# Score matmul order in the stick-breaking prompt phase; reordered key/query copies on GpSimd and a new split of the softmax work in the dilated prompt phase

A Trainium2 kernel in raw Bass, reviewed for correctness before it was run.

## The reference

~~~python
import math
import jax, jax.numpy as jnp
from jax import lax
import numpy as np
D_MODEL = 1024
BATCH = 1
SEQ = 2048
DEPTH = 1
DEC_BATCH = 8
DEC_SEQ = 4
PAST_LEN = 8192
PAGE_SIZE = 128
HEAD_DIM = 64
MIX_WIDTH = D_MODEL
N_HEADS_SB = (MIX_WIDTH // HEAD_DIM) // 2
N_HEADS_DIL = MIX_WIDTH // HEAD_DIM - N_HEADS_SB
W_SB = N_HEADS_SB * HEAD_DIM
W_DIL = N_HEADS_DIL * HEAD_DIM
DILATIONS = ((128, 1), (512, 4), (2048, 16))
W_MAX = max(w for w, _ in DILATIONS)
ROT_DIM = HEAD_DIM // 4
ROPE_THETA = 500000.0
Q_BLOCK = 128
PLE_DIM = 256
SB_BIAS_INIT = -8.0
EPS = 1e-6
kernel_name = "hymba_stickbreak_dilated_decoder_step"
def _rmsnorm(x, g):
    xf = x.astype(jnp.float32)
    out = xf * lax.rsqrt(jnp.mean(xf * xf, axis=-1, keepdims=True) + EPS)
    return (out * g.astype(jnp.float32)).astype(x.dtype)
def _rope(x, pos):
    half = ROT_DIM // 2
    inv = jnp.power(ROPE_THETA, -(jnp.arange(half, dtype=jnp.float32) * 2.0 / ROT_DIM))
    ang = pos.astype(jnp.float32)[:, None] * inv[None, :]
    cos = jnp.cos(ang)[:, None, :]
    sin = jnp.sin(ang)[:, None, :]
    xf = x.astype(jnp.float32)
    x1 = xf[..., :half]
    x2 = xf[..., half:ROT_DIM]
    out = jnp.concatenate([x1 * cos - x2 * sin, x2 * cos + x1 * sin, xf[..., ROT_DIM:]], axis=-1)
    return out.astype(x.dtype)
def _heads(t):
    return t.reshape(t.shape[:-1] + (-1, HEAD_DIM))
def _project(x, attn_norm, w_in):
    h = _rmsnorm(x, attn_norm)
    proj = jnp.einsum('bsd,de->bse', h, w_in)
    q_sb, k_sb, v_sb, z_sb, q_dl, k_dl, v_dl, z_dl = jnp.split(proj, 8, axis=-1)
    return (_heads(q_sb), _heads(k_sb), _heads(v_sb), z_sb,
            _heads(q_dl), _heads(k_dl), _heads(v_dl), z_dl)
def _stick_breaking(q, k, v, q_pos, k_pos, bias):
    z = jnp.einsum('bqhd,bkhd->bhqk', q, k).astype(jnp.float32) / math.sqrt(HEAD_DIM)
    z = z + bias.astype(jnp.float32)[None, :, None, None]
    mask = (k_pos[None, :] < q_pos[:, None])[None, None]
    log_1m = jnp.where(mask, jax.nn.log_sigmoid(-z), 0.0)
    rest = lax.cumsum(log_1m, axis=3, reverse=True) - log_1m
    a = jnp.where(mask, jnp.exp(jax.nn.log_sigmoid(z) + rest), 0.0)
    return jnp.einsum('bhqk,bkhd->bqhd', a.astype(v.dtype), v)
def _stick_breaking_prompt(q, k, v, bias):
    b, s, h, dh = q.shape
    nb = s // Q_BLOCK
    qb = q.reshape(b, nb, Q_BLOCK, h, dh).transpose(1, 0, 2, 3, 4)
    qpos = jnp.arange(s, dtype=jnp.int32).reshape(nb, Q_BLOCK)
    kpos = jnp.arange(s, dtype=jnp.int32)
    out = lax.map(lambda a: _stick_breaking(a[0], k, v, a[1], kpos, bias), (qb, qpos))
    return out.transpose(1, 0, 2, 3, 4).reshape(b, s, h, dh)
def _dilated_prompt(q, k, v, window, dil):
    b, s, h, dh = q.shape
    n_keys = window // dil
    blk = n_keys
    L = s // dil
    nb = -(-L // blk)
    pad = nb * blk - L
    def sub(t):
        t = t.reshape(b, L, dil, h, dh).transpose(0, 2, 1, 3, 4)
        t = jnp.pad(t, ((0, 0), (0, 0), (0, pad), (0, 0), (0, 0)))
        return t.reshape(b, dil, nb, blk, h, dh)
    def band(t):
        prev = jnp.pad(t, ((0, 0), (0, 0), (1, 0), (0, 0), (0, 0), (0, 0)))[:, :, :-1]
        return jnp.concatenate([prev, t], axis=3)
    qs = sub(q)
    kb = band(sub(k))
    vb = band(sub(v))
    sc = jnp.einsum('bgnqhd,bgnkhd->bgnhqk', qs, kb).astype(jnp.float32) / math.sqrt(HEAD_DIM)
    i = jnp.arange(blk)[:, None]
    j = jnp.arange(2 * blk)[None, :]
    dist = blk + i - j
    in_win = (dist >= 0) & (dist <= n_keys)
    mask = in_win[None] & ((jnp.arange(nb)[:, None, None] > 0) | (j[None] >= blk))
    sc = jnp.where(mask[None, None, :, None], sc, -jnp.inf)
    m = jnp.max(sc, axis=-1, keepdims=True)
    pw = jnp.exp(sc - m)
    l = jnp.sum(pw, axis=-1, keepdims=True)
    o = jnp.einsum('bgnhqk,bgnkhd->bgnqhd', (pw / l).astype(v.dtype), vb)
    lse = (m + jnp.log(l))[..., 0]
    o = o.reshape(b, dil, nb * blk, h, dh)[:, :, :L].transpose(0, 2, 1, 3, 4).reshape(b, s, h, dh)
    lse = lse.transpose(0, 1, 2, 4, 3).reshape(b, dil, nb * blk, h)[:, :, :L]
    lse = lse.transpose(0, 2, 1, 3).reshape(b, s, h)
    return o, lse
def _dilated_sample(q, k_all, v_all, window, dil, n_buf):
    n_keys = window // dil
    t = q.shape[1]
    idx = n_buf + jnp.arange(t)[:, None] - dil * jnp.arange(n_keys + 1)[None, :]
    valid = idx >= 0
    idx = jnp.maximum(idx, 0)
    kg = k_all[:, idx]
    vg = v_all[:, idx]
    sc = jnp.einsum('bqhd,bqjhd->bhqj', q, kg).astype(jnp.float32) / math.sqrt(HEAD_DIM)
    sc = jnp.where(valid[None, None], sc, -jnp.inf)
    m = jnp.max(sc, axis=-1, keepdims=True)
    pw = jnp.exp(sc - m)
    l = jnp.sum(pw, axis=-1, keepdims=True)
    o = jnp.einsum('bhqj,bqjhd->bqhd', (pw / l).astype(v_all.dtype), vg)
    lse = (m + jnp.log(l))[..., 0].transpose(0, 2, 1)
    return o, lse
def _combine(outs, lses):
    w = jax.nn.softmax(jnp.stack(lses, axis=0), axis=0)
    o = jnp.sum(w[..., None] * jnp.stack(outs, axis=0).astype(jnp.float32), axis=0)
    return o.astype(outs[0].dtype)
def _qk_norm_rope(q, k, pos, q_norm, k_norm):
    return _rope(_rmsnorm(q, q_norm), pos), _rope(_rmsnorm(k, k_norm), pos)
def _merge(x, o_sb, z_sb, o_dl, z_dl, p, out_norm_sb, out_norm_dil, w_out, w_ple, w_ple_gate):
    b, s = x.shape[0], x.shape[1]
    y_sb = _rmsnorm(o_sb.reshape(b, s, W_SB), out_norm_sb) * jax.nn.silu(z_sb)
    y_dl = _rmsnorm(o_dl.reshape(b, s, W_DIL), out_norm_dil) * jax.nn.silu(z_dl)
    x = x + jnp.einsum('bse,ed->bsd', jnp.concatenate([y_sb, y_dl], axis=-1), w_out)
    gate = jax.nn.sigmoid(jnp.einsum('bsd,de->bse', x, w_ple_gate))
    return x + gate * jnp.einsum('bsp,pd->bsd', p, w_ple)
def setup_inputs(seed: int = 0) -> dict:
    key = jax.random.key(seed)
    ks = jax.random.split(key, 24)
    f32 = jnp.float32
    n_pages = PAST_LEN // PAGE_SIZE
    n_used = DEC_BATCH * n_pages
    n_phys = n_used + max(1, n_used // 4)
    n_buf = min(W_MAX, PAST_LEN)
    nrm = lambda k, shp, sc=1.0: jax.random.normal(k, shp, f32) * sc
    page_table = jax.random.permutation(ks[0], n_phys)[:n_used].reshape(DEC_BATCH, n_pages).astype(jnp.int32)
    return {
        "x_prompt": nrm(ks[1], (BATCH, SEQ, D_MODEL)),
        "x_sample": nrm(ks[2], (DEC_BATCH, DEC_SEQ, D_MODEL)),
        "cache_k_sb": nrm(ks[3], (DEPTH, n_phys, PAGE_SIZE, N_HEADS_SB, HEAD_DIM)),
        "cache_v_sb": nrm(ks[4], (DEPTH, n_phys, PAGE_SIZE, N_HEADS_SB, HEAD_DIM)),
        "cache_k_win": nrm(ks[5], (DEPTH, DEC_BATCH, n_buf, N_HEADS_DIL, HEAD_DIM)),
        "cache_v_win": nrm(ks[6], (DEPTH, DEC_BATCH, n_buf, N_HEADS_DIL, HEAD_DIM)),
        "page_table": page_table,
        "p_prompt": nrm(ks[7], (DEPTH, BATCH, SEQ, PLE_DIM)),
        "p_sample": nrm(ks[8], (DEPTH, DEC_BATCH, DEC_SEQ, PLE_DIM)),
        "attn_norm": 1.0 + nrm(ks[9], (DEPTH, D_MODEL), 0.02),
        "w_in": nrm(ks[10], (DEPTH, D_MODEL, 4 * MIX_WIDTH), D_MODEL ** -0.5),
        "sb_bias": SB_BIAS_INIT + nrm(ks[18], (DEPTH, N_HEADS_SB), 0.1),
        "q_norm_dil": 1.0 + nrm(ks[11], (DEPTH, HEAD_DIM), 0.02),
        "k_norm_dil": 1.0 + nrm(ks[12], (DEPTH, HEAD_DIM), 0.02),
        "out_norm_sb": 1.0 + nrm(ks[13], (DEPTH, W_SB), 0.02),
        "out_norm_dil": 1.0 + nrm(ks[14], (DEPTH, W_DIL), 0.02),
        "w_out": nrm(ks[15], (DEPTH, MIX_WIDTH, D_MODEL), MIX_WIDTH ** -0.5),
        "w_ple": nrm(ks[16], (DEPTH, PLE_DIM, D_MODEL), PLE_DIM ** -0.5),
        "w_ple_gate": nrm(ks[17], (DEPTH, D_MODEL, D_MODEL), D_MODEL ** -0.5),
    }
def reference(x_prompt, x_sample, cache_k_sb, cache_v_sb, cache_k_win, cache_v_win, page_table,
              p_prompt, p_sample, attn_norm, w_in, sb_bias, q_norm_dil, k_norm_dil, out_norm_sb,
              out_norm_dil, w_out, w_ple, w_ple_gate):
    seq = x_prompt.shape[1]
    dec_b, dec_s = x_sample.shape[0], x_sample.shape[1]
    n_pages = page_table.shape[1]
    past = n_pages * cache_k_sb.shape[2]
    pos_p = jnp.arange(seq, dtype=jnp.int32)
    pos_s = past + jnp.arange(dec_s, dtype=jnp.int32)
    kpos_s = jnp.arange(past + dec_s, dtype=jnp.int32)
    wp = min(W_MAX, seq)
    xp, xs = x_prompt, x_sample
    ksb_p, vsb_p, ksb_s, vsb_s = [], [], [], []
    kw_p, vw_p, kw_s, vw_s = [], [], [], []
    for i in range(DEPTH):
        qa, ka, va, za, qb, kb, vb, zb = _project(xp, attn_norm[i], w_in[i])
        o_sb = _stick_breaking_prompt(qa, ka, va, sb_bias[i])
        qb, kb = _qk_norm_rope(qb, kb, pos_p, q_norm_dil[i], k_norm_dil[i])
        outs, lses = [], []
        for (win, dil) in DILATIONS:
            o, l = _dilated_prompt(qb, kb, vb, win, dil)
            outs.append(o)
            lses.append(l)
        o_dl = _combine(outs, lses)
        xp = _merge(xp, o_sb, za, o_dl, zb, p_prompt[i], out_norm_sb[i], out_norm_dil[i],
                    w_out[i], w_ple[i], w_ple_gate[i])
        ksb_p.append(ka)
        vsb_p.append(va)
        kw_p.append(kb[:, seq - wp:])
        vw_p.append(vb[:, seq - wp:])
        qa, ka, va, za, qb, kb, vb, zb = _project(xs, attn_norm[i], w_in[i])
        k_past = cache_k_sb[i][page_table].reshape(dec_b, past, N_HEADS_SB, HEAD_DIM)
        v_past = cache_v_sb[i][page_table].reshape(dec_b, past, N_HEADS_SB, HEAD_DIM)
        k_all = jnp.concatenate([k_past.astype(ka.dtype), ka], axis=1)
        v_all = jnp.concatenate([v_past.astype(va.dtype), va], axis=1)
        o_sb = _stick_breaking(qa, k_all, v_all, pos_s, kpos_s, sb_bias[i])
        qb, kb = _qk_norm_rope(qb, kb, pos_s, q_norm_dil[i], k_norm_dil[i])
        n_buf = cache_k_win.shape[2]
        kw_all = jnp.concatenate([cache_k_win[i].astype(kb.dtype), kb], axis=1)
        vw_all = jnp.concatenate([cache_v_win[i].astype(vb.dtype), vb], axis=1)
        outs, lses = [], []
        for (win, dil) in DILATIONS:
            o, l = _dilated_sample(qb, kw_all, vw_all, win, dil, n_buf)
            outs.append(o)
            lses.append(l)
        o_dl = _combine(outs, lses)
        xs = _merge(xs, o_sb, za, o_dl, zb, p_sample[i], out_norm_sb[i], out_norm_dil[i],
                    w_out[i], w_ple[i], w_ple_gate[i])
        ksb_s.append(ka)
        vsb_s.append(va)
        kw_s.append(kw_all[:, dec_s:])
        vw_s.append(vw_all[:, dec_s:])
    return (xp, xs,
            jnp.stack(ksb_p), jnp.stack(vsb_p), jnp.stack(ksb_s), jnp.stack(vsb_s),
            jnp.stack(kw_p), jnp.stack(vw_p), jnp.stack(kw_s), jnp.stack(vw_s))
_drawn_inputs = setup_inputs
def setup_inputs(seed=0):
    import zlib
    import numpy as np
    out = dict(_drawn_inputs(seed))
    spreads = {}
    factors = {'attn_norm': 2.82,
     'q_norm_dil': 8.0,
     'k_norm_dil': 3.121,
     'out_norm_sb': 8.0,
     'out_norm_dil': 8.0}
    for name, (base, spread) in spreads.items():
        noise = np.random.default_rng([zlib.crc32(name.encode()), seed]).standard_normal(out[name].shape)
        drawn = base * np.exp(spread * noise) if base else spread * noise
        out[name] = __import__('jax').numpy.asarray(drawn.astype(out[name].dtype))
    for name, factor in factors.items():
        out[name] = (out[name] * factor).astype(out[name].dtype)
    return out
~~~

## The kernel before

This version passed the check below.

Parts that the change does not touch are left out, as marked.

~~~python
import math
import concourse.bass as bass
from concourse import mybir
from contextlib import ExitStack
F32 = mybir.dt.float32
F32R = mybir.dt.float32r
I32 = mybir.dt.int32
ALU = mybir.AluOpType
ACT = mybir.ActivationFunctionType
AX = mybir.AxisListType
P = 128
D = 1024
SEQ = 2048
DEC_B, DEC_S = 8, 4
NS = DEC_B * DEC_S
H, DH = 8, 64
W = H * DH
PAIRS = H // 2
PAGE, PAGES = 128, 64
WIN = 2048
PLE = 256
EPS = 1e-6
TILES = SEQ // P
KC = D // P
ROT = DH // 4
NEG = -2.0 ** 126
BIG = 2.0 ** 60
LN_EXP_SET = 6
class Mem:
# ... lines 30 to 36 left out
    def sb(self, name, shape, dt=F32):
        return self.ctx.enter_context(self.nc.sbuf_tensor(f"{self.tag}_{name}", shape, dt))
    def ps(self, name, shape):
        return self.ctx.enter_context(self.nc.psum_tensor(f"{self.tag}_{name}", shape, F32))
    def sem(self, name):
        self.used.append(self.nc.alloc_semaphore(name=f"{self.tag}_{name}"))
# ... lines 43 to 58 left out
TICK = [None]
# ... lines 60 to 79 left out
def project(nc, t, half, held, ahead_loaded, pair_loaded):
    mixer_b = half == 1
    GROUPS = 4
    C0 = half * GROUPS * W
    C1 = GROUPS * W
    QK_STEPS = 6
    ctx = ExitStack()
    with ctx:
# ... lines 88 to 149 left out
        HALF_WIN = (WIN - DEC_S) // 2
        PARTS = 3
        AHEAD = 4 if mixer_b else 0
# ... lines 153 to 432 left out
def stick_breaking_prompt(nc, t, held, pair_loaded, dil_qk_loaded):
    QT = 512 // P
    NQ = TILES // QT
    STEPS = []
# ... lines 437 to 439 left out
    NP = len(STEPS)
    G = NP * PAIRS
    NALL = NQ * PAIRS
    EARLY = 2
    PIECES = 3
    ZS = 3
    LINEAR = 30.0
# ... lines 447 to 482 left out
    with ctx:
# ... lines 484 to 507 left out
        E = m.sb("E", [P, 3, 512])
        LE = m.sb("LE", [P, 2, 512])
        acc = m.sb("acc", [P, 2, 512])
        o_out = m.sb("o_out", [P, 2, TILES, P])
        Z = m.ps("Z", [P, ZS, 2, 512])
        total = m.ps("total", [P, 512])
        L = m.ps("L", [P, 512])
# ... lines 515 to 541 left out
        def wait_free(eng, g):
            if g < ZS:
                if g > 0:
                    eng.wait_ge(turn_lo, g)
                return
            eng.wait_ge(a_done, g - ZS + 1)
        def wait_split_read(eng, g):
            if step(g)[2] == 0:
                eng.wait_ge(sum_done, 2 * g + 2)
            else:
                eng.wait_ge(total_done, totals_to(g))
        @block.sync
        def _(sp):
            sp.dma_start(ident[:, :], t["ident"][:, :]).then_inc(ident_loaded, 16)
            sp.dma_start(suffix[:, :, :], t["suffix"].rearrange("a p c -> p a c")).then_inc(consts, 16)
            sp.dma_start(bias[:, :], t["sb_bias"][0:1, :].to_broadcast([P, H])).then_inc(consts, 16)
            for n, tiles in enumerate((slice(0, QT), slice(QT, TILES))):
                sp.dma_start(v_all[:, tiles, :], v_rows[:, tiles, :]).then_inc(v_loaded[n], 16)
            for n in range(NALL):
                if n + NQ < NALL:
# ... lines 562 to 571 left out
            for Q in range(NQ):
                sp.wait_ge(o_copied, NQ * (PAIRS - 1) + Q + 1)
                tiles = slice(QT * Q, QT * Q + QT)
                sp.dma_start(o_rows[:, tiles, (PAIRS - 1) * P:PAIRS * P],
                             o_out[:, (PAIRS - 1) % 2, tiles, :]).then_inc(o_stored[(PAIRS - 1) % 2], 16)
            sp.wait_ge(o_stored[0], 16 * (PAIRS // 2))
            sp.wait_ge(o_stored[1], 16 * (PAIRS // 2 - 1 + NQ))
        @block.gpsimd
        def _(pool):
            nc.gpsimd.memset(zeros[:, :], 0.0).then_inc(zeroed, 1)
            nc.gpsimd.memset(lift[:, :], 0.0).then_inc(zeroed, 1)
            pool.wait_ge(zeroed, 2)
            for r in range(0, P, 32):
                nc.gpsimd.memset(lift[r:r + 1, :], 1.0).then_inc(zeroed, 1)
            def high(g):
                c, b = first_col(g), g % 2
                for h in range(2):
                    pool.wait_ge(sp_done, 2 * g + h + 1)
                    if g >= 2:
                        wait_split_read(pool, g - 2)
                    nc.gpsimd.tensor_copy(sp_hi[:, b, h, c:512], sp_[:, b, h, c:512]).then_inc(hi_done, 1)
            for g in range(G):
                high(g)
        @block.vector
        def _(dve):
# ... lines 597 to 599 left out
            nc.vector.tensor_copy(bias_hi[:, :], bias[:, :]).then_inc(set_up, 1)
            nc.vector.tensor_copy(ident_r[:, :], ident[:, :]).then_inc(set_up, 1)
            dve.wait_ge(zeroed, 6)
            nc.vector.tensor_copy(lift_r[:, :], lift[:, :]).then_inc(set_up, 1)
            nc.vector.tensor_scalar(later_r[:, :], suffix[:, 0, :], -NEG, None, ALU.mult).then_inc(set_up, 1)
            dve.wait_ge(set_up, 5)
            nc.vector.tensor_tensor(bias_lo[:, :], bias[:, :], bias_hi[:, :].bitcast(F32), ALU.subtract).then_inc(set_up, 1)
# ... lines 607 to 615 left out
            for p in range(PAIRS):
                nc.vector.tensor_scalar(bias_row[:, p, :], zeros[:, :], bias_at[:, p:p + 1], None, ALU.add).then_inc(set_up, 1)
            def first_fill(n):
                dve.wait_ge(turn_hi, n + 1)
                cols = slice(n * 512, (n + 1) * 512)
                nc.vector.tensor_tensor(T_lo[:, 0, :, cols], Z[:, n + 1, :, :], T_hi[:, 0, :, cols].bitcast(F32),
                                        ALU.subtract).then_inc(turn_lo, 1)
            def fill(g):
                e, p, a, b = fill_at(g)
                dve.wait_ge(turn_hi, e + 1)
                cols = slice(a * P, b * P)
                nc.vector.tensor_tensor(T_lo[:, p % 2, :, cols], Z[:, z(g), :, fill_cols(g)],
                                        T_hi[:, p % 2, :, cols].bitcast(F32), ALU.subtract).then_inc(turn_lo, 1)
            def softplus(g, h):
                c, b = first_col(g), g % 2
# ... lines 631 to 634 left out
                nc.vector.scalar_tensor_tensor(out=sp_[:, b, h, c:512], in0=Z[:, z(g), h, c:512], scalar=LINEAR,
                                               in1=el[:, b, h, c:512], op0=ALU.max, op1=ALU.min).then_inc(sp_done, 1)
            def low(g, h):
                c, b = first_col(g), g % 2
# ... lines 639 to 641 left out
            def scale(g):
# ... lines 643 to 652 left out
                op.then_inc(L_read, 1)
            def add(g):
                p, Q, j, s = step(g)
                if s > 0:
# ... lines 657 to 660 left out
                    nc.vector.tensor_tensor(acc[:, Q % 2, c0:512], acc[:, Q % 2, c0:512], LE[:, g % 2, c0:512],
                                            ALU.add).then_inc(acc_done, 1)
            for n in range(EARLY):
                first_fill(n)
# ... lines 665 to 681 left out
        def _(act):
            load_exp_ln_table(nc, act)
            def first_fill(n):
                act.wait_ge(turned, n + 1)
                nc.scalar.activation(T_hi[:, 0, :, n * 512:(n + 1) * 512], Z[:, n + 1, :, :], ACT.Copy).then_inc(turn_hi, 1)
            def fill(g):
                e, p, a, b = fill_at(g)
                act.wait_ge(turned, e + 1)
                nc.scalar.activation(T_hi[:, p % 2, :, a * P:b * P], Z[:, z(g), :, fill_cols(g)], ACT.Copy).then_inc(turn_hi, 1)
            def put_out(n, slot):
                p, Q = n // NQ, n % NQ
# ... lines 693 to 695 left out
                nc.scalar.activation(o_out[:, p % 2, QT * Q:QT * Q + QT, :].rearrange("p (b n) d -> p b (n d)", b=2),
                                     Z[:, slot, :, 0:2 * P], ACT.Copy).then_inc(o_copied, 1)
            def exp(g):
                c = first_col(g)
                act.wait_ge(z_done, 2 * g + 2)
                if g >= 2:
                    act.wait_ge(sp_done, 2 * g - 2)
                nc.scalar.activation(el[:, g % 2, :, c:512], Z[:, z(g), :, c:512], ACT.Exp).then_inc(exp_done, 1)
            def ln(g):
                c = first_col(g)
                act.wait_ge(exp_done, g + 1)
                nc.scalar.activation(el[:, g % 2, :, c:512], el[:, g % 2, :, c:512], ACT.Ln, bias=1.0).then_inc(ln_done, 1)
            def weights(g):
                c = first_col(g)
                act.wait_ge(sum_done, 2 * g + 2)
                if g >= 2:
                    act.wait_ge(av_done, g - 1)
                nc.scalar.activation(a[:, g % 2, :, c:512], Z[:, z(g), :, c:512], ACT.Exp).then_inc(a_done, 1)
            def left(g):
                c0 = first_col(g - 1)
                act.wait_ge(total_done, totals_to(g - 1))
                if g >= 3:
                    act.wait_ge(L_read, g - 2)
                nc.scalar.activation(E[:, g % 3, c0:512], total[:, c0:512], ACT.Exp).then_inc(E_done, 1)
            for n in range(EARLY):
                first_fill(n)
# ... lines 722 to 739 left out
        def _(pe):
# ... lines 741 to 759 left out
                                             acc[:, n % 2, x * P:(x + 1) * P], ident[:, :])
                tr.then_inc(o_turned, 1)
            def score(g):
                c, (p, Q, j, s) = first_col(g), step(g)
                wait_free(pe, g)
                if turn_at(g) is not None:
                    turn_out(turn_at(g), z(g))
                if fill_at(g) is not None:
                    fill(g)
                if s == 0:
                    pe.wait_ge(turn_lo, fills_to(quarter(g) + 1))
                keys, qs = slice(j * P, (j + 1) * P), slice(Q * 512 + c, Q * 512 + 512)
                for h in range(2):
                    r = slice(h * DH, (h + 1) * DH)
                    nc.tensor.matmul(Z[:, z(g), h, c:512], lift_r[r, :], bias_row[r, p, c:512], start=True, stop=False,
                                     skip_group_check=True)
                if diagonal(g):
                    for h in range(2):
                        nc.tensor.matmul(Z[:, z(g), h, c:c + P], ident_r[:, :], later_r[:, :], start=False, stop=False,
                                         skip_group_check=True)
                for n, (kt, qt) in enumerate(((T_hi, T_hi), (T_lo, T_hi), (T_hi, T_lo))):
                    for h in range(2):
                        r = slice(h * DH, (h + 1) * DH)
                        mm = nc.tensor.matmul(Z[:, z(g), h, c:512], kt[r, p % 2, 1, keys], qt[r, p % 2, 0, qs],
                                              start=False, stop=(n == 2), skip_group_check=True)
                        if n == 2:
                            mm.then_inc(z_done, 1)
            def sums(g):
                c, b = first_col(g), g % 2
                if fill_at(g) is not None:
                    pe.wait_ge(turn_lo, fill_at(g)[0] + 1)
                for h in range(2):
                    pe.wait_ge(hi_done, 2 * g + h + 1)
                    nc.tensor.matmul(Z[:, z(g), h, c:512], suf_r[:, :], sp_hi[:, b, h, c:512], start=False,
                                     stop=False, skip_group_check=True)
                for h in range(2):
                    pe.wait_ge(lo_done, 2 * g + h + 1)
                    nc.tensor.matmul(Z[:, z(g), h, c:512], suf_r[:, :], sp_lo[:, b, h, c:512], start=False,
                                          stop=True, skip_group_check=True).then_inc(sum_done, 1)
            def totals(g):
                c, b, (p, Q, j, s) = first_col(g), g % 2, step(g)
# ... lines 801 to 866 left out
def dilated_prompt(nc, t, held, dil_qk_loaded, paged_loaded):
    DILS = (1, 4, 16)
    NB = len(DILS)
    ITEMS = []
# ... lines 871 to 873 left out
    NI = len(ITEMS)
    G = NI * PAIRS
    FILLS = 8
    CLOSES = [br == 2 or x % 4 == 2 for br, x in ITEMS]
    GROUPS = sum(CLOSES)
# ... lines 879 to 893 left out
    def fill_of(g):
        return sum(not c for c in CLOSES[:g % NI])
    def branch(g):
        return NB * (g // NI) + ITEMS[g % NI][0]
    def branch_end(b):
        return NI * (b // NB) + sum(x[0] <= b % NB for x in ITEMS)
    def starts(g):
        return g % NI == 0 or ITEMS[g % NI][0] != ITEMS[g % NI - 1][0]
    def ends(g):
        return g + 1 == branch_end(branch(g))
    def dmas_to(b):
        return sum(DILS[e % NB] for e in range(b % 2, b + 1, 2))
    ctx = ExitStack()
    with ctx:
        m = Mem(nc, ctx, "dil")
        ident = m.sb("ident", [P, P])
        ident_r = m.sb("ident_r", [P, P], F32R)
        masks = m.sb("masks", [P, 3, 512])
        masks_r = m.sb("masks_r", [P, 3, 512], F32R)
        qk_odd = m.sb("qk_odd", [P, 2 * TILES * P])
        v_br = m.sb("v_br", [P, 2, TILES, P])
        T_hi = m.sb("T_hi", [P, 2, 2, SEQ], F32R)
        T_lo = m.sb("T_lo", [P, 2, 2, SEQ], F32R)
        sc = m.sb("sc", [P, 2, 2, 512])
        pT = m.sb("pT", [P, 2, 2, 512])
        oT = m.sb("oT", [P, 512])
        inv = m.sb("inv", [P, 2, 4, 2])
        keep = m.sb("keep", [P, 2, 2, TILES, 2])
        lse = m.sb("lse", [P, 2, TILES, 2])
        o_out = m.sb("o_out", [P, 2, TILES, P])
        Z = m.ps("Z", [P, 4, 512])
        ps_T = m.ps("ps_T", [P, 2, 512])
        O = m.ps("O", [P, 512])
        OB = m.ps("OB", [P, 512])
        ident_loaded = m.sem("ident_loaded")
        masks_loaded = m.sem("masks_loaded")
        consts_r = m.sem("consts_r")
        v_loaded = m.sems("v_loaded", 2)
        qk_odd_loaded = m.sem("qk_odd_loaded")
        turned = m.sem("turned")
        turn_hi = m.sem("turn_hi")
        turn_lo = m.sem("turn_lo")
        z_done = m.sem("z_done")
        max_done = m.sem("max_done")
        exp_done = m.sem("exp_done")
        pt_done = m.sems("pt_done", 2)
        pt_copied = m.sems("pt_copied", 2)
        av_done = m.sem("av_done")
        oT_copied = m.sem("oT_copied")
        inv_done = m.sem("inv_done")
        o_turned = m.sem("o_turned")
        o_scaled = m.sem("o_scaled")
        ln_done = m.sem("ln_done")
        lse_done = m.sem("lse_done")
        stored = m.sems("stored", 2)
        qk_bufs = (held, qk_odd)
# ... lines 950 to 954 left out
        def _(sp):
# ... lines 956 to 965 left out
            load_dilated_qk(sp, t, qk_odd, 1, qk_odd_loaded)
            sp.wait_ge(turned, FILLS)
            load_dilated_qk(sp, t, held, 2, dil_qk_loaded)
            for b in range(NB * PAIRS - 2):
                sp.wait_ge(av_done, branch_end(b))
                load_v(b + 2)
                if b == 1:
                    sp.wait_ge(turned, 2 * FILLS)
                    load_dilated_qk(sp, t, qk_odd, 3, qk_odd_loaded)
            sp.wait_ge(turned, 3 * FILLS)
            load_paged_constants(sp, t, held, paged_loaded)
        @block.gpsimd
        def _(pool):
            def store(b):
                p, br = b // NB, b % NB
                cols, runs = slice(p * P, (p + 1) * P), TILES // DILS[br]
                for r in range(DILS[br]):
                    if br == 2 and r % 4 == 0:
                        pool.wait_ge(o_scaled, group(branch_end(b) - 1) + 1 - (DILS[br] - r) // 4 + 1)
                    if br < 2 and r == 0:
                        pool.wait_ge(o_scaled, group(branch_end(b) - 1) + 1)
                    pool.dma_start(run_rows(t["o_dil"][br], br, r)[:, :, cols],
                                   o_out[:, b % 2, r * runs:(r + 1) * runs, :]).then_inc(stored[b % 2], 16)
                pool.wait_ge(lse_done, b + 1)
                for r in range(DILS[br]):
                    pool.dma_start(run_rows(t["lse_dil"][br], br, r)[:, :, 2 * p:2 * p + 2],
                                   lse[:, b % 2, r * runs:(r + 1) * runs, :]).then_inc(stored[b % 2], 16)
            for b in range(NB * PAIRS):
                store(b)
            for s in range(2):
                pool.wait_ge(stored[s], 2 * 16 * dmas_to(NB * PAIRS - 2 + s))
        @block.vector
        def _(dve):
            dve.wait_ge(ident_loaded, 16)
            nc.vector.tensor_copy(ident_r[:, :], ident[:, :]).then_inc(consts_r, 1)
            dve.wait_ge(masks_loaded, 16)
            nc.vector.tensor_copy(masks_r[:, :, :], masks[:, :, :]).then_inc(consts_r, 1)
            def low(p, f, src):
                dve.wait_ge(turn_hi, FILLS * p + f + 1)
                cols = slice((f % 4) * 512, (f % 4 + 1) * 512)
                nc.vector.tensor_tensor(T_lo[:, p % 2, f // 4, cols], src, T_hi[:, p % 2, f // 4, cols].bitcast(F32),
                                        ALU.subtract).then_inc(turn_lo, 1)
            def copy_weights(g):
                dve.wait_ge(pt_done[1], g + 1)
                if g >= 2:
                    dve.wait_ge(av_done, g - 1)
                nc.vector.tensor_copy(pT[:, g % 2, 1, :], ps_T[:, 1, :]).then_inc(pt_copied[1], 1)
            def maxima(g):
                p, br, x = item(g)
                b, nt = branch(g), count(g)
                if starts(g) and b >= 2:
                    dve.wait_ge(lse_done, b - 1)
                for h in range(2):
                    dve.wait_ge(z_done, 2 * g + h + 1)
                    nc.vector.tensor_reduce(keep[:, b % 2, 0, x:x + nt, h],
                                            Z[:, 2 * (g % 2) + h, :].rearrange("p (n k) -> p n k", n=nt),
                                            AX.X, ALU.max, negate=True).then_inc(max_done, 1)
            def take_out(g):
                p, br, x = item(g)
                b, x4 = branch(g), x - x % 4
                dve.wait_ge(av_done, g + 1)
                if group(g) > 0:
                    dve.wait_ge(o_turned, group(g))
                nc.vector.tensor_copy(oT[:, :], O[:, :]).then_inc(oT_copied, 1)
                dve.wait_ge(exp_done, 2 * g + 2)
                nc.vector.reciprocal(inv[:, group(g) % 2, :, :], keep[:, b % 2, 1, x4:x4 + 4, :]).then_inc(inv_done, 1)
            def put_out(g):
                p, br, x = item(g)
                b, x4 = branch(g), x - x % 4
                dve.wait_ge(o_turned, group(g) + 1)
                dve.wait_ge(inv_done, group(g) + 1)
                if x4 == 0 and b >= 2:
                    dve.wait_ge(stored[b % 2], 2 * 16 * dmas_to(b - 2))
                nc.vector.tensor_tensor(o_out[:, b % 2, x4:x4 + 4, :].rearrange("p n (h d) -> p (n h) d", d=DH),
                                        OB[:, :].rearrange("p (n d) -> p n d", d=DH),
                                        inv[:, group(g) % 2, :, :].rearrange("p n h -> p (n h)").unsqueeze(2)
                                        .to_broadcast([P, 8, DH]), ALU.mult).then_inc(o_scaled, 1)
                if ends(g):
                    dve.wait_ge(ln_done, b + 1)
                    nc.vector.tensor_tensor(lse[:, b % 2, :, :], lse[:, b % 2, :, :], keep[:, b % 2, 0, :, :],
                                            ALU.subtract).then_inc(lse_done, 1)
            for f in range(FILLS):
                low(0, f, Z[:, f % 4, :])
            for g in range(-2, G + 2):
                if 0 <= g < G:
                    copy_weights(g)
                if g + 2 < G:
                    maxima(g + 2)
                if 0 <= g - 2 < G:
                    if CLOSES[(g - 2) % NI]:
                        put_out(g - 2)
                    elif (g - 2) // NI + 1 < PAIRS:
                        low((g - 2) // NI + 1, fill_of(g - 2), OB[:, :])
                if 0 <= g - 1 < G and CLOSES[(g - 1) % NI]:
                    take_out(g - 1)
        @block.scalar
        def _(act):
            load_exp_ln_table(nc, act)
            def high(p, f, src):
                act.wait_ge(turned, FILLS * p + f + 1)
                nc.scalar.activation(T_hi[:, p % 2, f // 4, (f % 4) * 512:(f % 4 + 1) * 512], src, ACT.Copy).then_inc(turn_hi, 1)
            def copy_weights(g):
                act.wait_ge(pt_done[0], g + 1)
                if g >= 2:
                    act.wait_ge(av_done, g - 1)
                nc.scalar.activation(pT[:, g % 2, 0, :], ps_T[:, 0, :], ACT.Copy).then_inc(pt_copied[0], 1)
            def weights(g):
                p, br, x = item(g)
                b, nt = branch(g), count(g)
                w = 512 // nt
                for h in range(2):
                    act.wait_ge(max_done, 2 * g + h + 1)
                    if g >= 2:
                        act.wait_ge(pt_done[h], g - 1)
                    for n in range(nt):
                        cols = slice(n * w, (n + 1) * w)
                        e = nc.scalar.activation(sc[:, g % 2, h, cols], Z[:, 2 * (g % 2) + h, cols], ACT.Exp,
                                                 bias=keep[:, b % 2, 0, x + n, h:h + 1],
                                                 accum_out=keep[:, b % 2, 1, x + n, h:h + 1])
                    e.then_inc(exp_done, 1)
            def logs(g):
                b = branch(g)
                act.wait_ge(exp_done, 2 * g + 2)
                if b >= 2:
                    act.wait_ge(stored[b % 2], 2 * 16 * dmas_to(b - 2))
                nc.scalar.activation(lse[:, b % 2, :, :], keep[:, b % 2, 1, :, :], ACT.Ln).then_inc(ln_done, 1)
            for f in range(FILLS):
                high(0, f, Z[:, f % 4, :])
            for g in range(-1, G + 2):
                if 0 <= g < G:
                    copy_weights(g)
                if g + 1 < G:
                    weights(g + 1)
                if 0 <= g < G and ends(g):
                    logs(g)
                if 0 <= g - 2 < G and not CLOSES[(g - 2) % NI] and (g - 2) // NI + 1 < PAIRS:
                    high((g - 2) // NI + 1, fill_of(g - 2), OB[:, :])
        @block.tensor
        def _(pe):
# ... lines 1105 to 1110 left out
            def turn_weights(g):
                for h in range(2):
                    pe.wait_ge(exp_done, 2 * g + h + 1)
                    if g >= 1:
                        pe.wait_ge(pt_copied[h], g)
                    for n in range(4):
                        tr = nc.tensor.transpose(ps_T[:, h, n * P:(n + 1) * P], sc[:, g % 2, h, n * P:(n + 1) * P], ident[:, :])
                    tr.then_inc(pt_done[h], 1)
            def score(g):
                p, br, x0 = item(g)
                u, dil, nt = p % 2, DILS[br], count(g)
                w = 512 // nt
                kind = 2 if br == 2 else (0 if blocks(g)[0][2] else 1)
                if x0 == 0 and br == 0:
                    pe.wait_ge(turn_lo, FILLS * p + FILLS)
                if g >= 2:
                    pe.wait_ge(exp_done, 2 * (g - 2) + 2)
                for h in range(2):
                    nc.tensor.matmul(Z[:, 2 * (g % 2) + h, :], ident_r[:, :], masks_r[:, kind, :], start=True, stop=False,
                                     skip_group_check=True)
                for n, (x, pos, head) in enumerate(blocks(g)):
                    kpos = pos - dil * P if (w == 2 * P and not head) else pos
                    own = slice(pos, pos + dil * (P - 1) + 1, dil)
                    ks = slice(kpos, kpos + dil * (w - 1) + 1, dil)
                    for c, (qt, kt) in enumerate(((T_hi, T_hi), (T_lo, T_hi), (T_hi, T_lo))):
                        for h in range(2):
                            r = slice(h * DH, (h + 1) * DH)
                            mm = nc.tensor.matmul(Z[:, 2 * (g % 2) + h, n * w:(n + 1) * w], qt[r, u, 0, own], kt[r, u, 1, ks],
                                                  start=False, stop=(c == 2), skip_group_check=True)
                            if n == nt - 1 and c == 2:
                                mm.then_inc(z_done, 1)
            def weigh(g):
                p, br, x0 = item(g)
                b = branch(g)
                for h in range(2):
                    pe.wait_ge(pt_copied[h], g + 1)
                if starts(g):
                    pe.wait_ge(v_loaded[b % 2], 16 * dmas_to(b))
                if opens(g) and group(g) > 0:
                    pe.wait_ge(oT_copied, group(g))
# ... lines 1151 to 1166 left out
            for f in range(FILLS):
                if f >= 4:
                    pe.wait_ge(turn_lo, f - 3)
                turn_in(0, f, Z[:, f % 4, :])
            pe.wait_ge(consts_r, 2)
            for g in range(-2, G + 2):
# ... lines 1173 to 1178 left out
                if 0 <= g - 2 < G:
                    p = (g - 2) // NI
                    if CLOSES[(g - 2) % NI]:
                        if group(g - 2) > 0:
                            pe.wait_ge(o_scaled, group(g - 2))
                        if p + 1 < PAIRS:
                            pe.wait_ge(turn_lo, FILLS * (p + 1) + fill_of(g - 2))
                        turn_out(g - 2)
                    elif p + 1 < PAIRS:
# ... lines 1188 to 1191 left out
                        if f > 0:
                            pe.wait_ge(turn_lo, FILLS * (p + 1) + f)
                        turn_in(p + 1, f, OB[:, :])
def stick_breaking_sample(nc, t, held, paged_loaded):
    C = H * DEC_S
    NC = 4
    GP = 4
    CK = GP * PAGE
    SPP = NC * GP
    NSB = PAGES // SPP
    N = DEC_B * NSB
    RING = 2 * NC
    LANES = PAGE // GP
    GROUPS = PAGES // GP
    TB = 4
    ctx = ExitStack()
    with ctx:
# ... lines 1209 to 1230 left out
        S = m.sb("S", [P, CK])
# ... lines 1232 to 1238 left out
        Z = m.ps("Z", [P, 512])
        AT = m.ps("AT", [P, 512])
        O = m.ps("O", [P, 512])
        R = m.ps("R", [P, 512])
# ... lines 1243 to 1276 left out
        NCONST = 10
        block = ctx.enter_context(nc.Block())
        @block.sync
        def _(sp):
            sp.dma_start(every_table[:, :], t["page_table"].rearrange("b n -> (b n)").rearrange("(a n) -> a n", a=1)
                         .to_broadcast([P, DEC_B * PAGES])).then_inc(lanes_loaded, 16)
            sp.dma_start(lane[:, :], t["lane"][:, :]).then_inc(lanes_loaded, 16)
            for b in range(DEC_B):
# ... lines 1285 to 1309 left out
        def _(dve):
# ... lines 1311 to 1321 left out
            dve.wait_ge(q_turned, 1)
            nc.vector.tensor_copy(qT[:, :, :], ps_T[:, 0, 0:PAIRS * NS].rearrange("p (a n) -> p a n", n=NS)).then_inc(q_copied, 1)
            nc.vector.tensor_copy(kT_new[:, :, :], ps_T[:, 1, 0:PAIRS * NS].rearrange("p (a n) -> p a n", n=NS)) \
                .then_inc(q_copied, 1)
# ... lines 1326 to 1339 left out
            dve.wait_ge(n_act, 2)
            nc.vector.tensor_tensor(spn[:, :, :], spn[:, :, :], zn[:, :, :], ALU.max).then_inc(n_step, 1)
            dve.wait_ge(n_step, 3)
            nc.vector.tensor_tensor(spn[:, :, :], spn[:, :, :], fresh[:, :, :], ALU.mult).then_inc(n_step, 1)
            dve.wait_ge(n_step, 4)
            for b in range(DEC_B):
                sc = nc.vector.tensor_tensor_scan(Sn[:, b, :], ones[0:C, 0:NS], spn[:, b, ::-1], 0.0, ALU.mult, ALU.add)
            sc.then_inc(n_step, 1)
            dve.wait_ge(n_step, 5)
            nc.vector.tensor_tensor(an[:, :, :], zn[:, :, :], Sn[:, :, ::-1], ALU.subtract).then_inc(n_step, 1)
# ... lines 1350 to 1353 left out
            dve.wait_ge(n_turned, 1)
            nc.vector.tensor_scalar(base[:, :], AT[:, 0:DEC_B], -1.0, bias[:, 0:1], ALU.mult, ALU.add).then_inc(n_copied, 1)
            nc.vector.tensor_copy(aT_new[:, :, :].rearrange("p b c -> p (b c)"), ps_T[0:NS, 3, 0:DEC_B * C]).then_inc(n_copied, 1)
            dve.wait_ge(n_copied, 2)
            def copy_pair(n, x):
                j, i, g = x // GP, x % GP, SPP * n + x
                dve.wait_ge(k_turned, g + 1)
                if n > 0:
                    dve.wait_ge(scored, n)
                nc.vector.tensor_copy(kT[:, j, i, :], ps_T[:, x % TB, :]).then_inc(kT_odd, 1)
            def cut(n):
                dve.wait_ge(exp_done, n + 1)
                nc.vector.tensor_scalar(sp_[:, :], sp_[:, :], BIG, None, ALU.min).then_inc(cut_done, 1)
            def softplus(n):
                dve.wait_ge(ln_done, n + 1)
                nc.vector.scalar_tensor_tensor(out=sp_[:, :], in0=Z[:, :], scalar=bias[:, 0:1], in1=sp_[:, :],
                                               op0=ALU.add, op1=ALU.max).then_inc(sp_done, 1)
            def scan(n):
                s = n % NSB
                dve.wait_ge(sp_done, n + 1)
                if n > 0:
                    dve.wait_ge(arg_done, n)
                    dve.wait_ge(off_done, n)
                nc.vector.tensor_tensor_scan(S[:, :], ones[:, :], sp_[:, ::-1], 0.0, ALU.mult, ALU.add).then_inc(S_done, 1)
                if s < NSB - 1:
                    dve.wait_ge(S_done, n + 1)
# ... lines 1380 to 1385 left out
            def argument(n):
                b = n // NSB
                dve.wait_ge(off_done, n + 1)
                nc.vector.tensor_tensor(shift[:, :], AT[:, 0:1], base[:, b:b + 1], ALU.add).then_inc(shift_done, 1)
                dve.wait_ge(shift_done, n + 1)
                nc.vector.scalar_tensor_tensor(out=a[:, :], in0=Z[:, :], scalar=shift[:, 0:1], in1=S[:, ::-1],
                                               op0=ALU.add, op1=ALU.subtract).then_inc(arg_done, 1)
            def mask(b):
                dve.wait_ge(av_done, NSB * b + NSB)
                if b > 0:
                    dve.wait_ge(picked, b)
                nc.vector.tensor_tensor(o_own[:, :], O[:, :], own[:, :], ALU.mult).then_inc(o_masked, 1)
            for n in range(-1, N):
                nxt = n + 1 < N
# ... lines 1400 to 1422 left out
        def _(act):
            load_exp_ln_table(nc, act)
            act.wait_ge(paged_loaded, 16 * (NCONST + NC * H))
            act.wait_ge(n_step, 1)
            nc.scalar.activation(spn[:, :, :], zn[:, :, :], ACT.Exp).then_inc(n_act, 1)
            act.wait_ge(n_step, 2)
            nc.scalar.activation(spn[:, :, :], spn[:, :, :], ACT.Ln, bias=1.0).then_inc(n_act, 1)
            act.wait_ge(n_step, 7)
            nc.scalar.activation(an[:, :, :], an[:, :, :], ACT.Exp).then_inc(n_act, 1)
            def copy_pair(n, x):
                j, i, g = x // GP, x % GP, SPP * n + x
                act.wait_ge(k_turned, g + 1)
                if n > 0:
                    act.wait_ge(scored, n)
                nc.scalar.activation(kT[:, j, i, :], ps_T[:, x % TB, :], ACT.Copy).then_inc(kT_even, 1)
            def exp(n):
                act.wait_ge(scored, n + 1)
                nc.scalar.activation(sp_[:, :], Z[:, :], ACT.Exp, bias=bias[:, 0:1]).then_inc(exp_done, 1)
            def ln(n):
                act.wait_ge(cut_done, n + 1)
                nc.scalar.activation(sp_[:, :], sp_[:, :], ACT.Ln, bias=1.0).then_inc(ln_done, 1)
            def weights(n):
                act.wait_ge(arg_done, n + 1)
                nc.scalar.activation(a[:, :], a[:, :], ACT.Exp).then_inc(a_done, 1)
            def copy_weights(n):
                act.wait_ge(a_turned, n + 1)
                if n > 0:
                    act.wait_ge(av_done, n)
                nc.scalar.activation(aT[:, :, :].rearrange("p i c -> p (i c)"), AT[:, :], ACT.Copy).then_inc(aT_copied, 1)
            def copy_rows(b):
                act.wait_ge(picked, b + 1)
                if b > 0:
                    act.wait_ge(stored, 16 * b)
                nc.scalar.activation(o_row[:, :], R[0:DEC_S, :], ACT.Copy).then_inc(row_copied, 1)
            for n in range(-1, N):
                nxt = n + 1 < N
# ... lines 1459 to 1577 left out
def dilated_sample(nc, t):
    C = H * DEC_S
    E = 4
    STEPS = DEC_B // E
    NA = 512 // P
    NT = 2 * NA
    KEYS = 2 * 512 + DEC_S
    ctx = ExitStack()
    with ctx:
# ... lines 1587 to 1608 left out
        F = m.ps("F", [P, 512])
        O = m.ps("O", [P, 512])
        R = m.ps("R", [P, 512])
# ... lines 1612 to 1638 left out
        TILES_PER_STEP = 2 * E * NA
# ... lines 1640 to 1819 left out
def merge(nc, t):
    PC = PLE // P
    N = TILES + 1
    ctx = ExitStack()
    with ctx:
# ... lines 1825 to 1846 left out
        T = m.ps("T", [P, 2, 512])
# ... lines 1848 to 1878 left out
        SH, FS = 10, 4
# ... lines 1880 to 1884 left out
        NW = len(sets)
# ... lines 1886 to 2259 left out
def build(nc, t):
    for name, shape in (("q_sb", [SEQ, W]), ("z_sb", [SEQ, W]), ("q_dl", [SEQ, W]), ("z_dl", [SEQ, W]),
# ... lines 2262 to 2266 left out
        t[name] = nc.dram_tensor(f"scratch_{name}", shape, F32).ap()
    with nc.semaphore("tick") as tick:
        TICK[0] = tick
        ahead_loaded = [nc.alloc_semaphore(name=f"ahead_loaded{c}") for c in range(4)]
        pair_loaded = [nc.alloc_semaphore(name=f"pair_loaded{x}") for x in range(4)]
        dil_qk_loaded = nc.alloc_semaphore(name="dil_qk_loaded")
        paged_loaded = nc.alloc_semaphore(name="paged_loaded")
        with nc.sbuf_tensor("held", [P, 2 * TILES * P], F32) as held:
# ... lines 2275 to 2283 left out
INPUTS = ["x_prompt", "x_sample", "cache_k_sb", "cache_v_sb", "cache_k_win", "cache_v_win", "page_table",
          "p_prompt", "p_sample", "attn_norm", "w_in", "sb_bias", "q_norm_dil", "k_norm_dil", "out_norm_sb",
          "out_norm_dil", "w_out", "w_ple", "w_ple_gate"]
OUTPUTS = [("y_prompt", (1, SEQ, D)), ("y_sample", (DEC_B, DEC_S, D)),
# ... lines 2288 to 2291 left out
def shape_constants():
# ... lines 2293 to 2314 left out
    out["win_count"] = np.tile(out["win_count"], (4, 1))
# ... lines 2316 to 2318 left out
    out["own_head4"] = np.tile(out["own_head"], (4, 1))
# ... lines 2320 to 2330 left out
def kernel(**inputs):
# ... lines 2332 to 2340 left out
    for name, a in arrays.items():
        t[name[3:]] = nc.dram_tensor(name, a.shape, mybir.dt.from_np(a.dtype), kind="ExternalInput").ap()
    for name, shape in OUTPUTS:
        t[name] = nc.dram_tensor(f"out_{name}", shape, F32, kind="ExternalOutput").ap()
# ... lines 2345 to 2348 left out
~~~

## The change

In the stick-breaking phase the diagonal mask product now opens the accumulation group, and the bias product adds onto it. In the dilated phase GpSimd lays out the turned queries and keys by residue modulo 4 (into `D_hi`/`D_lo`) and then modulo 16 (back into `T_hi`/`T_lo`), so that every score matmul reads contiguous columns. For the dilation-16 branch, the second head's maximum is subtracted on the Vector engine, so the Scalar engine needs one exponential instead of four. In exchange, the Scalar engine takes over that head's weight copy, and the Vector engine forms the row sums.

~~~diff
--- before.py
+++ after.py
@@ -768,16 +768,16 @@
                     fill(g)
                 if s == 0:
                     pe.wait_ge(turn_lo, fills_to(quarter(g) + 1))
                 keys, qs = slice(j * P, (j + 1) * P), slice(Q * 512 + c, Q * 512 + 512)
+                if diagonal(g):
+                    for h in range(2):
+                        nc.tensor.matmul(Z[:, z(g), h, c:c + P], ident_r[:, :], later_r[:, :], start=True, stop=False,
+                                         skip_group_check=True)
                 for h in range(2):
                     r = slice(h * DH, (h + 1) * DH)
-                    nc.tensor.matmul(Z[:, z(g), h, c:512], lift_r[r, :], bias_row[r, p, c:512], start=True, stop=False,
-                                     skip_group_check=True)
-                if diagonal(g):
-                    for h in range(2):
-                        nc.tensor.matmul(Z[:, z(g), h, c:c + P], ident_r[:, :], later_r[:, :], start=False, stop=False,
-                                         skip_group_check=True)
+                    nc.tensor.matmul(Z[:, z(g), h, c:512], lift_r[r, :], bias_row[r, p, c:512], start=not diagonal(g),
+                                     stop=False, skip_group_check=True)
                 for n, (kt, qt) in enumerate(((T_hi, T_hi), (T_lo, T_hi), (T_hi, T_lo))):
                     for h in range(2):
                         r = slice(h * DH, (h + 1) * DH)
                         mm = nc.tensor.matmul(Z[:, z(g), h, c:512], kt[r, p % 2, 1, keys], qt[r, p % 2, 0, qs],
@@ -902,8 +902,12 @@
     def ends(g):
         return g + 1 == branch_end(branch(g))
     def dmas_to(b):
         return sum(DILS[e % NB] for e in range(b % 2, b + 1, 2))
+    def short(g):
+        return ITEMS[g % NI][0] == 2
+    def shorts(g):
+        return sum(short(e) for e in range(g + 1))
     ctx = ExitStack()
     with ctx:
         m = Mem(nc, ctx, "dil")
         ident = m.sb("ident", [P, P])
@@ -913,8 +917,10 @@
         qk_odd = m.sb("qk_odd", [P, 2 * TILES * P])
         v_br = m.sb("v_br", [P, 2, TILES, P])
         T_hi = m.sb("T_hi", [P, 2, 2, SEQ], F32R)
         T_lo = m.sb("T_lo", [P, 2, 2, SEQ], F32R)
+        D_hi = m.sb("D_hi", [P, 2, SEQ], F32R)
+        D_lo = m.sb("D_lo", [P, 2, SEQ], F32R)
         sc = m.sb("sc", [P, 2, 2, 512])
         pT = m.sb("pT", [P, 2, 2, 512])
         oT = m.sb("oT", [P, 512])
         inv = m.sb("inv", [P, 2, 4, 2])
@@ -932,9 +938,13 @@
         qk_odd_loaded = m.sem("qk_odd_loaded")
         turned = m.sem("turned")
         turn_hi = m.sem("turn_hi")
         turn_lo = m.sem("turn_lo")
+        by_four = m.sem("by_four")
+        by_sixteen = m.sem("by_sixteen")
         z_done = m.sem("z_done")
+        max_kept = m.sem("max_kept")
+        sum_done = m.sem("sum_done")
         max_done = m.sem("max_done")
         exp_done = m.sem("exp_done")
         pt_done = m.sems("pt_done", 2)
         pt_copied = m.sems("pt_copied", 2)
@@ -989,10 +999,33 @@
                 pool.wait_ge(lse_done, b + 1)
                 for r in range(DILS[br]):
                     pool.dma_start(run_rows(t["lse_dil"][br], br, r)[:, :, 2 * p:2 * p + 2],
                                    lse[:, b % 2, r * runs:(r + 1) * runs, :]).then_inc(stored[b % 2], 16)
-            for b in range(NB * PAIRS):
-                store(b)
+            def order_by_four(p):
+                pool.wait_ge(turn_lo, FILLS * p + FILLS)
+                if p > 0:
+                    pool.wait_ge(z_done, 2 * branch_end(NB * (p - 1) + 1))
+                    pool.wait_ge(by_sixteen, 4 * p)
+                for T, D in ((T_hi, D_hi), (T_lo, D_lo)):
+                    for e in range(2):
+                        nc.gpsimd.tensor_copy(D[:, e, :].rearrange("p (r s) -> p r s", r=4),
+                                              T[:, p % 2, e, :].bitcast(F32).rearrange("p (s r) -> p r s", r=4)).then_inc(by_four, 1)
+            def order_by_sixteen(p):
+                pool.wait_ge(z_done, 2 * branch_end(NB * p))
+                pool.wait_ge(by_four, 4 * p + 4)
+                for T, D in ((T_hi, D_hi), (T_lo, D_lo)):
+                    for e in range(2):
+                        nc.gpsimd.tensor_copy(T[:, p % 2, e, :].rearrange("p (b r a) -> p b r a", b=4, r=4),
+                                              D[:, e, :].bitcast(F32).rearrange("p (r a b) -> p b r a", r=4, b=4)) \
+                            .then_inc(by_sixteen, 1)
+            order_by_four(0)
+            for p in range(PAIRS):
+                order_by_sixteen(p)
+                store(NB * p)
+                store(NB * p + 1)
+                if p + 1 < PAIRS:
+                    order_by_four(p + 1)
+                store(NB * p + 2)
             for s in range(2):
                 pool.wait_ge(stored[s], 2 * 16 * dmas_to(NB * PAIRS - 2 + s))
         @block.vector
         def _(dve):
@@ -1016,19 +1049,32 @@
                 if starts(g) and b >= 2:
                     dve.wait_ge(lse_done, b - 1)
                 for h in range(2):
                     dve.wait_ge(z_done, 2 * g + h + 1)
-                    nc.vector.tensor_reduce(keep[:, b % 2, 0, x:x + nt, h],
-                                            Z[:, 2 * (g % 2) + h, :].rearrange("p (n k) -> p n k", n=nt),
-                                            AX.X, ALU.max, negate=True).then_inc(max_done, 1)
+                    tiles = Z[:, 2 * (g % 2) + h, :].rearrange("p (n k) -> p n k", n=nt)
+                    top = nc.vector.tensor_reduce(keep[:, b % 2, 0, x:x + nt, h], tiles, AX.X, ALU.max, negate=True)
+                    if short(g) and h == 1:
+                        top.then_inc(max_kept, 1)
+                        dve.wait_ge(max_kept, shorts(g))
+                        nc.vector.tensor_tensor(tiles, tiles, keep[:, b % 2, 0, x:x + nt, 1].unsqueeze(2).to_broadcast([P, nt, P]),
+                                                ALU.add).then_inc(max_done, 1)
+                    else:
+                        top.then_inc(max_done, 1)
+            def sums(g):
+                p, br, x = item(g)
+                dve.wait_ge(exp_done, 2 * g + 2)
+                nc.vector.tensor_reduce(keep[:, branch(g) % 2, 1, x:x + 4, 1],
+                                        sc[:, g % 2, 1, :].rearrange("p (n k) -> p n k", n=4), AX.X, ALU.add).then_inc(sum_done, 1)
             def take_out(g):
                 p, br, x = item(g)
                 b, x4 = branch(g), x - x % 4
                 dve.wait_ge(av_done, g + 1)
                 if group(g) > 0:
                     dve.wait_ge(o_turned, group(g))
                 nc.vector.tensor_copy(oT[:, :], O[:, :]).then_inc(oT_copied, 1)
                 dve.wait_ge(exp_done, 2 * g + 2)
+                if short(g):
+                    dve.wait_ge(sum_done, shorts(g))
                 nc.vector.reciprocal(inv[:, group(g) % 2, :, :], keep[:, b % 2, 1, x4:x4 + 4, :]).then_inc(inv_done, 1)
             def put_out(g):
                 p, br, x = item(g)
                 b, x4 = branch(g), x - x % 4
@@ -1046,10 +1092,12 @@
                                             ALU.subtract).then_inc(lse_done, 1)
             for f in range(FILLS):
                 low(0, f, Z[:, f % 4, :])
             for g in range(-2, G + 2):
-                if 0 <= g < G:
+                if 0 <= g < G and not short(g):
                     copy_weights(g)
+                if 0 <= g < G and short(g):
+                    sums(g)
                 if g + 2 < G:
                     maxima(g + 2)
                 if 0 <= g - 2 < G:
                     if CLOSES[(g - 2) % NI]:
@@ -1068,16 +1116,24 @@
                 act.wait_ge(pt_done[0], g + 1)
                 if g >= 2:
                     act.wait_ge(av_done, g - 1)
                 nc.scalar.activation(pT[:, g % 2, 0, :], ps_T[:, 0, :], ACT.Copy).then_inc(pt_copied[0], 1)
+                if short(g):
+                    act.wait_ge(pt_done[1], g + 1)
+                    nc.scalar.activation(pT[:, g % 2, 1, :], ps_T[:, 1, :], ACT.Copy).then_inc(pt_copied[1], 1)
             def weights(g):
                 p, br, x = item(g)
                 b, nt = branch(g), count(g)
                 w = 512 // nt
                 for h in range(2):
                     act.wait_ge(max_done, 2 * g + h + 1)
                     if g >= 2:
                         act.wait_ge(pt_done[h], g - 1)
+                    if h == 1 and g >= 2 and short(g - 2):
+                        act.wait_ge(sum_done, shorts(g - 2))
+                    if short(g) and h == 1:
+                        nc.scalar.activation(sc[:, g % 2, 1, :], Z[:, 2 * (g % 2) + 1, :], ACT.Exp).then_inc(exp_done, 1)
+                        continue
                     for n in range(nt):
                         cols = slice(n * w, (n + 1) * w)
                         e = nc.scalar.activation(sc[:, g % 2, h, cols], Z[:, 2 * (g % 2) + h, cols], ACT.Exp,
                                                  bias=keep[:, b % 2, 0, x + n, h:h + 1],
@@ -1085,8 +1141,10 @@
                     e.then_inc(exp_done, 1)
             def logs(g):
                 b = branch(g)
                 act.wait_ge(exp_done, 2 * g + 2)
+                if short(g):
+                    act.wait_ge(sum_done, shorts(g))
                 if b >= 2:
                     act.wait_ge(stored[b % 2], 2 * 16 * dmas_to(b - 2))
                 nc.scalar.activation(lse[:, b % 2, :, :], keep[:, b % 2, 1, :, :], ACT.Ln).then_inc(ln_done, 1)
             for f in range(FILLS):
@@ -1122,21 +1180,26 @@
                 w = 512 // nt
                 kind = 2 if br == 2 else (0 if blocks(g)[0][2] else 1)
                 if x0 == 0 and br == 0:
                     pe.wait_ge(turn_lo, FILLS * p + FILLS)
+                if x0 == 0 and br == 1:
+                    pe.wait_ge(by_four, 4 * p + 4)
+                if x0 == 0 and br == 2:
+                    pe.wait_ge(by_sixteen, 4 * p + 4)
+                hi, lo = (D_hi, D_lo) if br == 1 else (T_hi[:, u, :, :], T_lo[:, u, :, :])
                 if g >= 2:
                     pe.wait_ge(exp_done, 2 * (g - 2) + 2)
                 for h in range(2):
                     nc.tensor.matmul(Z[:, 2 * (g % 2) + h, :], ident_r[:, :], masks_r[:, kind, :], start=True, stop=False,
                                      skip_group_check=True)
                 for n, (x, pos, head) in enumerate(blocks(g)):
-                    kpos = pos - dil * P if (w == 2 * P and not head) else pos
-                    own = slice(pos, pos + dil * (P - 1) + 1, dil)
-                    ks = slice(kpos, kpos + dil * (w - 1) + 1, dil)
-                    for c, (qt, kt) in enumerate(((T_hi, T_hi), (T_lo, T_hi), (T_hi, T_lo))):
+                    first = x - 1 if (w == 2 * P and not head) else x
+                    own = slice(x * P, (x + 1) * P)
+                    ks = slice(first * P, first * P + w)
+                    for c, (qt, kt) in enumerate(((hi, hi), (lo, hi), (hi, lo))):
                         for h in range(2):
                             r = slice(h * DH, (h + 1) * DH)
-                            mm = nc.tensor.matmul(Z[:, 2 * (g % 2) + h, n * w:(n + 1) * w], qt[r, u, 0, own], kt[r, u, 1, ks],
+                            mm = nc.tensor.matmul(Z[:, 2 * (g % 2) + h, n * w:(n + 1) * w], qt[r, 0, own], kt[r, 1, ks],
                                                   start=False, stop=(c == 2), skip_group_check=True)
                             if n == nt - 1 and c == 2:
                                 mm.then_inc(z_done, 1)
             def weigh(g):
~~~

## The check

The check is the build for the chip, then a run in the instruction-level simulator with its race detector on. The run must end, and the outputs must be finite and agree with the reference within bounds. The ways it can end:

A. it passes
B. a data race: two accesses to the same memory (SBUF, PSUM or DRAM) that nothing orders, a PSUM bank conflict among them
C. a semaphore race: a wait that different increments can meet, or an increment or clear that is not ordered with a wait and can change what the wait sees
D. deadlock or hang: instructions wait on each other for ever, whether the build finds the cycle, the simulator stops, or the run times out
E. NaN or inf turns up in an output or on the way
F. wrong values: finite, but they differ from the reference by more than the check allows
G. a read of memory that was never written or still holds another tile's data, or an access out of bounds
H. the build refuses the kernel: no space, an operand or instruction that the hardware rules do not allow, or a check of the builder such as low-precision accumulation
I. the chip stops the program with an error

## The review, before the run

Figures below take the hidden item list as 8 + 8 + 4 items per pair (NI = 20). That agrees with `FILLS = 8` and `CLOSES`.

**Stick-breaking group order.** On a diagonal step `start=True` now covers only `c:c+P`, and the bias matmul covers `c:512` with `start=not diagonal(g)`. The Trainium skill's page on PSUM says the opening matmul clears written-bits over the whole 2 KiB bank and leaves data alone. `Z[:, z(g), h, :]` is exactly one bank. The bias therefore adds in `c:c+P` and overwrites in `c+P:512`. Fill or turn-out data in columns below `c` is treated as before. The sum with -2^126 is unaffected by order.

**Layouts.**
- `D[r*512+s] = T[4s+r]`. Tile x = 4r+n then holds positions r+4(128n+k), which is the old `pos`/`dil` slice.
- `T'[b*512+r*128+a] = D[r*512+4a+b]` is position 16a+4b+r, so tile x = 4b+r holds residue x.
- `first = x - 1` stays inside one run, because heads use `x`. A head's 256 columns end inside its run.
- All 2048 columns of `D` are written. The copies write F32R, and re-rounding already rounded values changes nothing.

**T and D reuse.**
- `order_by_four(p)` waits for `turn_lo` at 8p+8, for branch-1 scores of pair p-1 (`z_done` 2(20(p-1)+16)), and for its own `by_sixteen` at 4p. These cover every reader of `D`.
- `order_by_sixteen(p)` overwrites `T[:, p % 2]` after `z_done` 2(20p+8) and `by_four` 4p+4, so branch 0 and the earlier copy have finished reading. Branch 1 reads only `D`.
- Pair p+2 refills that slot after `turned`. PE raises it behind the branch-2 scores of pair p, which waited for `by_sixteen`. The order is transitive.

**Pool order and deadlock.**
- `order_by_four(p+1)` needs the last fill, at Vector iteration 20p+16, and `store(3p+1)`, which needs iteration 20p+17. PE needs the result only for item 20(p+1)+8.
- `order_by_sixteen(p)` follows `store(3p-1)`, satisfied around iteration 20p+1, and needs scores through item 20p+7. PE needs it at item 20p+16.
- `stored` waits refer to branch b-2. For b = 3p+2 that is `store(3p)`, directly behind `order_by_sixteen(p)`. No cycle found.

**Short items.**
- Each `short` g raises `max_kept` and `sum_done` once, and `shorts(g)` counts through g. `max_done` and `exp_done` still rise twice per g.
- The in-place add on `Z` waits for `max_kept`. ACT waits for `max_done` 2g+2, and PE reuses the bank only after `exp_done`. PE's next score uses the other two banks.
- `sums(g)` reads `sc` after `exp_done` 2g+2. The overwrite by `weights(g+2)` waits for `sum_done`, as do `take_out` and `logs`.
- ACT waits on `sums(g-1)` inside `weights(g+1)`. That sum itself waits for ACT's earlier exponential and stands before `maxima(g+1)` in Vector's order, whose `max_done` ACT has waited for just before, so this wait adds no loop.
- `keep` column 1 (sums) and column 0 (`accum_out`) are disjoint. Slot reuse is still guarded by `lse_done`.

**Least trusted place: `pt_copied[1]`.** It now has two incrementing engines. At the 15 to 16 hand-over, ACT waits for `pt_done[1]` at 17. PE raises that only after `turn_weights(16)` passed `pe.wait_ge(pt_copied[h], g)`, which requires the Vector increment for item 15. At 19 to 20 the same chain runs the other way. The increments are totally ordered, so no wait can be met by the wrong one. ACT's write to `pT` sits behind the existing `av_done` wait.

**Space and build.** `D_hi` and `D_lo` add 32 KiB. With `held` the phase totals 196,416 bytes per partition (191.8 KiB), below the roughly 208 KiB that the skill's SBUF page gives as usable. Four more semaphores are harmless. The copies have at most three free dimensions, and the Vector add has one PSUM input and a 4-byte output.

**Numerics.** Adding -max before the exponential gives the same argument as the old bias. Masked entries still give zero, and sums stay fp32.

Chances: A 86%, B 4%, C 3%, D 2%, E 1%, F 2%, G 0.5%, H 1%, I 0.5%.

Forecast: A

## The result

The version passed the check. It also gave the right result on a Trainium2 chip.

## Why

The run passed with the race detector on, and the result was right on a Trainium2 chip. No variant with a line removed was run, so each slip below is reasoned from the code and is "not run". Numbers use the review's item list of 8 + 8 + 4 per pair. That list sits in lines left out, but `FILLS = 8` and `CLOSES` fit it.

**Group opening in stick-breaking.** On a diagonal step the mask product writes `c:c+P` with `start=True`, which clears the written-bits of the whole bank. The bias product follows with `start=not diagonal(g)`. It adds in the P columns whose bits are now set and overwrites in the rest. Had the bias kept `start=True`, it would have wiped the mask. Had it been `start=False` everywhere, off-diagonal steps would have had no opening product, and stale sums could have entered.

**The two re-layouts.** `D[r*512+s] = T[4s+r]`, and the second copy puts position 16a+4b+r at column b*512+r*128+a. Tile 4b+r then holds residue 4b+r, the order in which `o_out` and `run_rows` already count tiles. Swapping `b` and `r` on one side would have permuted the residues. The scores would have stayed finite but met the wrong values.

**Overwriting `T` in place.** `order_by_sixteen(p)` writes the tile that branch 0 reads. `pool.wait_ge(z_done, 2 * branch_end(NB * p))` clears the PE reads, and `pool.wait_ge(by_four, 4 * p + 4)` clears Pool's own earlier reads. In the other direction, `order_by_four(p)` waits for branch 1 of pair p-1 and for `by_sixteen` at 4p before it rewrites `D`. That `z_done` wait states the order directly; in the present call order the `o_scaled` wait in `store(NB * (p - 1) + 1)`, which Pool passes earlier, also comes after the branch-1 scores of pair p-1.

**Pool's program order.** `order_by_sixteen(p)` stands before `store(NB * p + 1)`. Suppose it stood behind it. In Vector's order, `maxima(20p+16)` (iteration 20p+14) precedes `put_out(20p+15)` (iteration 20p+17).
- Pool, at `store(3p+1)`, would wait for the `o_scaled` that this `put_out` raises.
- Vector, at the earlier `maxima(20p+16)`, would wait for PE's score of that item.
- PE would wait for `by_sixteen`, which Pool raises only after the store.

That is a cycle. The order as written avoids it.

**Short items.** The in-place add needs the freshly written maximum. `dve.wait_ge(max_kept, shorts(g))` supplies it, since one increment per short item matches the count. ACT reads the bank only after the add's `max_done`, and PE reuses it only after `exp_done`.

`logs(g)` reads sums that Vector now writes, and `act.wait_ge(sum_done, shorts(g))` orders the two. Without it, ACT's earlier waits reach `sums(g-1)` at most, so the logarithm would race with the last sum of the branch. The matching wait in `weights` is keyed on `short(g - 2)`, not on `short(g)`, so items 20 and 21 also honour the sums of 18 and 19.

**Two engines on `pt_copied[1]`.** Items 0 to 15 are raised by Vector and items 16 to 19 by ACT. ACT's copy of 16 waits for `pt_done[1]` at 17. PE raises that only in `turn_weights(16)`, after `pe.wait_ge(pt_copied[h], g)` has seen all sixteen Vector increments. The return at 20 runs through the same wait.

**Numbers.** Adding the negated maximum on Vector rounds once, as ACT's bias did, so the exponent's argument is unchanged. Only the order of the row sum may differ.

**Not settled.** No timing is shown, so nothing says whether the change is faster. Nor was each new wait checked for redundancy: `sums(g)` already precedes `maxima(g+2)` in Vector's order, so the `max_done` wait in `weights(g+2)` already covers what its `sum_done` wait asks.

## On a chip

The Trainium skill's GPSIMD page says consecutive Pool instructions are no barrier between the Q7 cores. Here the code waits on `by_four` and `by_sixteen` between dependent copies, each copy stays within its own partitions, and the chip run gave the right result. Speed on the chip rests on nothing shown.

## The review in hindsight

The forecast of A was right. The deciding step was naming `pt_copied[1]` as the place to trust least and closing it with numbers: "PE raises that only after `turn_weights(16)` passed `pe.wait_ge(pt_copied[h], g)`". A waited-on semaphore raised by two engines is a new structure here that a plain count of increments cannot clear, and the review traced both hand-overs.

The layout check was equally useful, because it wrote out both permutations and matched them to the tile numbering instead of trusting the `rearrange` strings. The SBUF sum of 196,416 bytes per partition agrees with the declarations shown.

One thin spot is "No cycle found" for Pool's queue. The iteration numbers given support it, but the review does not say which order of the Pool calls would have closed a cycle. That leaves a reader without the reason why `order_by_sixteen(p)` must stand before `store(NB * p + 1)`. It does not affect the forecast.

## What to carry to other kernels

When a change moves part of a job to another engine, look for every semaphore that now has two incrementing engines, and, where different increments could otherwise meet one of its waits, show at each hand-over that the second engine cannot start before the first engine's last increment. When a buffer is re-laid in place, list all readers of the old layout, the copying engine's own earlier reads among them, and find the wait for each. When an accumulation group opens with a narrower product, check that the next product adds where the bits are set and overwrites elsewhere, and that, within the group, no product after the first into each bank and 32-partition quadrant carries `start=True`, and the first does, unless the bits of its columns are already clear or the region was set to 0 beforehand with no `start=True` on any matmul.
